# A change to a kernel

A Trainium2 kernel in raw Bass. Each change is traced through the code before it is run; then its result is given, and at the end why.

## The inputs

From the reference program:

~~~python
D_MODEL = 1024
BATCH = 1
SEQ = 1024
DEPTH = 1
GRID_W = 64
CONV_W = 512
CONV_K = 3
N_HEADS = 8
HEAD_DIM = 64
ATTN_W = N_HEADS * HEAD_DIM
WIN_R = 8
WIN_C = 16
Q_ROWS = 8
Q_COLS = 16
K_COLS = 32
N_CBLK = GRID_W // Q_COLS
NEG_INF = -1e30
N_BRANCH = 2
PROJ_W = 3 * CONV_W + 3 * ATTN_W + N_BRANCH * D_MODEL
N_EXPERTS = 32
TOP_K = 4
D_EXPERT = D_MODEL
SWIGLU_ALPHA = 1.702
SWIGLU_LIMIT = 7.0
MOE_BLOCK = 128
NORM_EPS = 1e-6
kernel_name = "hybrid_shortconv_natten_moe_block"
_drawn_inputs = setup_inputs
def setup_inputs(seed: int = 0) -> dict:
    key = jax.random.key(seed)
    ks = jax.random.split(key, 20)
    f32 = jnp.float32
    nrm = lambda k, shape, scale: jax.random.normal(k, shape, f32) * scale
    L, D, E, F = DEPTH, D_MODEL, N_EXPERTS, D_EXPERT
    return {
        'x': nrm(ks[0], (BATCH, SEQ, D), 1.0),
        'norm_mix': 1.0 + nrm(ks[1], (L, D), 0.01),
        'w_in': nrm(ks[2], (L, D, PROJ_W), D ** -0.5),
        'conv_w': nrm(ks[3], (L, CONV_K, CONV_W), CONV_K ** -0.5),
        'w_out_conv': nrm(ks[4], (L, CONV_W, D), CONV_W ** -0.5),
        'q_norm': 1.0 + nrm(ks[5], (L, HEAD_DIM), 0.01),
        'k_norm': 1.0 + nrm(ks[6], (L, HEAD_DIM), 0.01),
        'rpb': nrm(ks[7], (L, N_HEADS, 2 * WIN_R - 1, 2 * WIN_C - 1), 0.02),
        'w_out_attn': nrm(ks[8], (L, ATTN_W, D), ATTN_W ** -0.5),
        'w_o': nrm(ks[9], (L, D, D), D ** -0.5),
        'norm_ffn': 1.0 + nrm(ks[10], (L, D), 0.01),
        'w_router': nrm(ks[11], (L, D, E), D ** -0.5),
        'b_router': nrm(ks[12], (L, E), 0.01),
        'w_gate': nrm(ks[13], (L, E, D, F), D ** -0.5),
        'b_gate': nrm(ks[14], (L, E, F), 0.01),
        'w_up': nrm(ks[15], (L, E, D, F), D ** -0.5),
        'b_up': nrm(ks[16], (L, E, F), 0.01),
        'w_down': nrm(ks[17], (L, E, F, D), F ** -0.5),
        'b_down': nrm(ks[18], (L, E, D), 0.01),
    }
def setup_inputs(seed=0):
    import zlib
    import numpy as np
    out = dict(_drawn_inputs(seed))
    spreads = {}
    factors = {'q_norm': 7.264,
     'k_norm': 8.0,
     'rpb': 17.458,
     'b_gate': 8.0,
     'b_up': 21.606,
     'b_down': 8.0}
    for name, (base, spread) in spreads.items():
        noise = np.random.default_rng([zlib.crc32(name.encode()), seed]).standard_normal(out[name].shape)
        drawn = base * np.exp(spread * noise) if base else spread * noise
        out[name] = __import__('jax').numpy.asarray(drawn.astype(out[name].dtype))
    for name, factor in factors.items():
        out[name] = (out[name] * factor).astype(out[name].dtype)
    return out
~~~

## The kernel

This version passes the check below. Parts that the changes do not touch are left out, as marked.

~~~python
from contextlib import ExitStack
import numpy as np
import concourse.bass as bass
from concourse import mybir
F32 = mybir.dt.float32
F32R = mybir.dt.float32r
BF16 = mybir.dt.bfloat16
I32 = mybir.dt.int32
U32 = mybir.dt.uint32
ALU = mybir.AluOpType
ACT = mybir.ActivationFunctionType
AX = mybir.AxisListType
P = 128
D = 1024
S = 1024
KT = D // P
TT = S // P
CONV = 512
HEADS, HD = 8, 64
GRID_W, ROWS = 64, S // 64
WIN_R, WIN_C = 8, 16
QR, QC = 8, 16
# ... lines 23 to 28 left out
E, TOPK = 32, 4
SLOTS = 160
PICKS = 2 * P
MAX_PASSES = E + S * TOPK // SLOTS
NT = MAX_PASSES + 4
DUMMY = S
ROWS_OUT = S + 2 * P
EPS = 1e-6
LIMIT, ALPHA = 7.0, 1.702
GU_CHUNKS = 8
D_CHUNKS = 4
# ... lines 40 to 46 stand in the diff
WIN = 15 * 63 + 48
def layout(np_inputs):
    a = {k: np.asarray(v) for k, v in np_inputs.items()}
    cols = lambda v: np.ascontiguousarray(v.reshape(-1, P).T)
    pad = np.zeros((HEADS, 23, 63), np.float32)
# ... lines 52 to 56 left out
    return {
# ... lines 58 to 63 left out
        "w_gate": a["w_gate"][0], "b_gate": a["b_gate"][0], "w_up": a["w_up"][0], "b_up": a["b_up"][0],
# ... lines 65 to 82 left out
def build(nc, A, out):
    ctx = ExitStack()
    with ctx:
        def sem(name):
            return ctx.enter_context(nc.semaphore(name))
        def sb(name, shape, dt=F32, where=ctx):
            return where.enter_context(nc.sbuf_tensor(name, shape, dt))
        psum = ctx.enter_context(nc.psum_tensor("psum", [P, 8 * 512], F32))
        bank = [psum[:, 512 * i:512 * i + 512] for i in range(8)]
        h2_rows = nc.dram_tensor("h2_rows", [ROWS_OUT, D], F32).ap()
        bias_parts = nc.dram_tensor("bias_parts", [3, 3, E, D], BF16).ap()
# ... lines 94 to 96 left out
        ring_lo = sb("ring_lo", [P, NSLOT, CH], F32R, where=parts)
        parts.close()
        ring = sb("ring", [P, NSLOT, CH])
# ... lines 100 to 104 left out
        wr = sb("wr", [P, KT, E])
        nmix = sb("nmix", [P, KT])
# ... lines 107 to 127 left out
        hT = sb("hT", [P, KT, S], where=mix)
# ... lines 129 to 135 left out
        ra, rb_ = ring[:, MSLOT, :], ring[:, MSLOT + 1, :]
# ... lines 137 to 143 left out
        bias_in = vb[:, 0, 0:2, :].rearrange("p a n -> p (a n)")[:, 0:3 * QD]
        bias_rest = vb[:, 1, 0:2, :].rearrange("p a n -> p (a n)")[:, 0:3 * QD]
        bias_bf = [vb[:, 2 + i // 2, 2 * (i % 2), :].bitcast(BF16)[:, 0:3 * QD] for i in range(3)]
# ... lines 147 to 158 left out
        h2T = [hT[:, 0, :].rearrange("p (k t) -> p k t", k=KT), hT[:, 1, :].rearrange("p (k t) -> p k t", k=KT)]
# ... lines 160 to 163 left out
        h_lo = sb("h_lo", [P, KT, S], F32R, where=gates)
        sb("qkT_place", [P, 8, S], where=gates)
        h_hi = sb("h_hi", [P, KT, S], F32R, where=gates)
        sb("ypre_oT_place", [P, 8, S], where=gates)
        sb("masks_place", [P, 6, KEYS], BF16, where=gates)
        gate_hi = sb("gate_hi", [P, 2 * D], F32R, where=gates)
        gates.close()
# ... lines 171 to 181 stand in the diff
        st = sb("st", [P, D], where=moe)
        gtb = sb("gtb", [P, QD], where=moe)
        utb = sb("utb", [P, QD], where=moe)
        stb = sb("stb", [P, QD], where=moe)
        ys = sb("ys", [P, D], where=moe)
        ysb = sb("ysb", [P, QD], where=moe)
        brow_gu = sb("brow_gu", [3, 2 * D], BF16, where=moe)
        brow_d = sb("brow_d", [3, D], BF16, where=moe)
        pick = sb("pick", [P, TT, PICKS], BF16, where=moe)
        slot_col = sb("slot_col", [P, TT, 1], where=moe)
        base = sb("base", [P, 1], where=moe)
        islot = sb("islot", [P, 12], where=moe)
        itmp = sb("itmp", [P, 4, 2], where=moe)
        gsum = sb("gsum", [P, 2], where=moe)
        idx_new = sb("idx_new", [P, 2], U32, where=moe)
        idx_cur = sb("idx_cur", [P, 2], U32, where=moe)
        gate_cur = sb("gate_cur", [P, 2], where=moe)
        rows_new = sb("rows_new", [P, 4], where=moe)
        rows_next = sb("rows_next", [P, 4], where=moe)
        rows_cur = sb("rows_cur", [P, 4], where=moe)
        warm = sb("warm", [P, 1], where=moe)
# ... lines 203 to 210 left out
        routed_bf = sb("routed_bf", [P, TT * E], BF16, where=route)
        before = sb("before", [P, TT + 1, E], where=route)
        npass = sb("npass", [P, E], where=route)
        scan = sb("scan", [P, 2, 16 + E], where=route)
        pexc = sb("pexc", [P, E], where=route)
# ... lines 216 to 223 stand in the diff
        pool_c = sem("pool_c")
        zero_out = sem("zero_out")
        x_in = [sem(f"x_in{i}") for i in range(2)]
        w_in = [sem(f"w_in{i}") for i in range(MSLOT)]
        w_used = sem("w_used")
        xsq = sem("xsq"); xvar = sem("xvar"); xrs = sem("xrs"); xnorm = sem("xnorm")
        xtr = sem("xtr"); xev = sem("xev")
        proj = sem("proj")
        qsq = sem("qsq"); qred = sem("qred"); qvar = sem("qvar"); qrs = sem("qrs"); qnorm = sem("qnorm"); qtr = sem("qtr"); qev = sem("qev")
        gain_ok = sem("gain_ok"); gain_in = sem("gain_in")
        vev = sem("vev"); v_moved = sem("v_moved")
        win_in = sem("win_in"); bias_ok = sem("bias_ok")
        sc = sem("sc"); smin = sem("smin"); sexp = sem("sexp"); sinv = sem("sinv"); snorm = sem("snorm")
        ptr = sem("ptr"); pev = sem("pev"); pvd = sem("pvd"); oev = sem("oev")
        uev = sem("uev"); cmul = sem("cmul"); cconv = sem("cconv"); bmul = sem("bmul")
        mtile = sem("mtile"); msig = sem("msig"); h_hi_ok = sem("h_hi_ok"); h_lo_ok = sem("h_lo_ok"); gate_hi_ok = sem("gate_hi_ok"); gate_lo_ok = sem("gate_lo_ok"); mmul = sem("mmul"); mixd = sem("mixd")
        e_mm = sem("e_mm"); xe_in = [sem(f"xe_in{i}") for i in range(2)]; e_x1 = sem("e_x1"); e_sq = sem("e_sq"); e_var = sem("e_var"); e_rs = sem("e_rs")
        e_xn = sem("e_xn"); e_tr = sem("e_tr"); e_ht = sem("e_ht"); e_lg = sem("e_lg"); e_lc = sem("e_lc"); e_mx = sem("e_mx"); e_ix = sem("e_ix")
# ... lines 242 to 249 stand in the diff
        g_xtr = sem("g_xtr"); g_xhi = sem("g_xhi"); g_xlo = sem("g_xlo")
        g_base = sem("g_base"); g_col = sem("g_col"); g_pick = sem("g_pick"); g_imm = sem("g_imm"); g_ich = sem("g_ich"); g_rows = sem("g_rows")
        g_shift = sem("g_shift"); g_copy = sem("g_copy"); g_free = sem("g_free")
        g_gat = sem("g_gat"); g_gatb = sem("g_gatb"); g_sc = sem("g_sc"); g_scb = sem("g_scb")
        held = sem("held")
        items = []
        wk = A["w_in"].rearrange("(k p) n -> p k n", p=P)
        for c0 in (2048, 1536, 2560):
            for kh in range(2):
                items.append([(wk[:, 4 * kh:4 * kh + 4, c0:c0 + 512], 0, 4, 512)])
# ... lines 260 to 268 left out
        for k2 in range(4):
            items.append([(wo[:, 2 * k2:2 * k2 + 2, :], 0, 2, D)])
# ... lines 271 to 275 left out
        IT_CONV, IT_MERGE, IT_WO = 6, 14, 30
        def item_view(n, off, k, w):
            return ring[:, n % MSLOT, off:off + k * w].rearrange("p (k n) -> p k n", k=k)
# ... lines 279 to 283 left out
        def unit(n):
            h, b = n // 8, n % 8
            rb, cb = b // 4, b % 4
            return h, rb, cb, 3 * rb + COL_VAR[cb]
        def q_evacs(n):
# ... lines 289 to 295 stand in the diff
        block = ctx.enter_context(nc.Block())
        @block.sync
        def _(e):
            for dst, src in ((nmix[:, :], A["nmix"]), (convw[:, :], A["convw"]),
                             (gain[:, :], A["qkgain"]), (br_row[:, :], A["b_r"]),
                             (wr[:, :, :], A["w_r"].rearrange("(k p) n -> p k n", p=P)),
                             (masks[:, :, :], A["masks"].rearrange("p (v n) -> p v n", v=6))):
                e.dma_start(dst, src).then_inc(consts_in, 16)
            e.dma_start(xt[0], A["x"][0:P, :]).then_inc(x_in[0], 16)
            e.dma_start(xt[1], A["x"][P:2 * P, :]).then_inc(x_in[1], 16)
            def load_item(n):
                if n >= MSLOT:
                    e.wait_ge(w_used, n - MSLOT + 1)
                for src, off, k, w in items[n]:
                    e.dma_start(item_view(n, off, k, w), src).then_inc(w_in[n % MSLOT], 16)
            load_item(0)
            load_item(1)
            for j, b in enumerate(("b_gate", "b_up", "b_down")):
                e.dma_start(bias_in[:, QD * j:QD * j + QD], A[b].rearrange("e (s n) -> (e s) n", s=4)).then_inc(bias_ld, 16)
# ... lines 315 to 320 left out
            for dst in (out, h2_rows):
                for r in (S, S + P):
                    e.dma_start(dst[r:r + P, :], oT[:, 0, :]).then_inc(zero_out, 16)
# ... lines 324 to 326 left out
            for i in range(3):
                for j in range(3):
                    e.dma_start(bias_parts[j, i, :, :].rearrange("e (s n) -> (e s) n", s=4), bias_bf[i][:, QD * j:QD * j + QD]).then_inc(bias_st, 16)
# ... lines 330 to 337 left out
            for t in range(TT):
                if t == 0:
                    e.wait_ge(oev, units)
                    e.wait_ge(mixd, 16)
                    e.dma_start(gain_row, A["nffn"].to_broadcast([P, D])).then_inc(gain_in, 16)
# ... lines 343 to 347 left out
                e.dma_start(h2_rows[P * t:P * t + P, :], xn[t % 2]).then_inc(h2_out[t % 2], 16)
                if t + 2 < TT:
                    e.wait_ge(x1_out[t % 2], 16 * (t // 2 + 1))
                    e.dma_start(xe[t % 2], A["x"][P * (t + 2):P * (t + 3), :]).then_inc(xe_in[t % 2], 16)
            wg = A["w_gate"].rearrange("e (k p) n -> p e k n", p=P)
# ... lines 353 to 383 stand in the diff
                exn = e.value_load(table[0:1, bass.ds(p + 1, 1)], min_val=0, max_val=E - 1)
# ... lines 385 to 397 stand in the diff
                load_down(n_loop, 8 + c, c, exl)
            hold(e, g_d, 2 * n_loop + 2)
            load_bias_d(exl)
            e.wait_ge(zero_out, 64)
            e.wait_ge(x1_out[0], 16 * TT // 2)
            e.wait_ge(x1_out[1], 16 * TT // 2)
        @block.gpsimd
        def _(e):
            e.sem_inc(g_free, 1)
# ... lines 407 to 438 left out
            for h in range(HEADS):
# ... lines 440 to 443 left out
                for v in range(6):
                    rb, cv = v // 3, v % 3
                    r0, c0 = (4, 0)[rb], (16, 8, 0)[cv]
                    if h:
                        e.wait_ge(smin, 8 * (h - 1) + LAST_USE[v] + 1)
                    e.tensor_tensor(bias[:, v, :].rearrange("p (r c) -> p r c", r=KR),
                                    masks[:, v, :].rearrange("p (r c) -> p r c", r=KR),
                                    win[:, r0:r0 + KR, c0:c0 + KC], ALU.subtract).then_inc(bias_ok, 1)
# ... lines 452 to 460 left out
            n_loop = e.value_load(table[0:1, 2 * NT:2 * NT + 1], min_val=1, max_val=MAX_PASSES)
            def pick_tokens(n, first):
                hold(e, g_col, n + 1)
                if not first:
                    hold(e, g_imm, n)
                for t in range(TT):
                    e.tensor_scalar(pick[:, t, :], iota_bf[:, :], slot_col[:, t, :], None, ALU.is_equal).then_inc(g_pick, 1)
            def gather(n, first):
                hold(e, g_rows, n + 1)
                if not first:
                    hold(e, g_xtr, n)
# ... lines 472 to 475 left out
            def scatter(n1):
                hold(e, g_y, 2 * n1 + 2)
# ... lines 478 to 481 left out
            def scattered(n):
                hold(e, g_sc, 16 * n)
                hold(e, g_scb, 16 * n)
# ... lines 485 to 491 left out
            with e.Fori(0, n_loop) as p:
# ... lines 493 to 498 left out
                e.sem_inc(g_free, 1)
            scatter(n_loop)
            scattered(n_loop)
            e.sem_inc(g_free, 1)
            scatter(n_loop + 1)
            scattered(n_loop + 1)
        @block.scalar
        def _(e):
            e.sem_inc(g_warm, 1)
            e.sem_inc(g_y, 2)
# ... lines 509 to 519 left out
            def transposed(n):
                e.wait_ge(qtr, n + 1)
                g, t = n // TT, n % TT
                src = bank[2 + n % 2][:, :].rearrange("p (h t) -> p h t", h=4)
                if g == 0:
                    e.activation(qkT[:, 0:4, P * t:P * t + P], src, ACT.Copy, scale=gain[:, 0:1]).then_inc(qev, 1)
                else:
                    for i in range(2):
                        rb, r = (2 * t + i) // QR, (2 * t + i) % QR
                        dst = qkT[:, 4:8, 512 * rb:512 * rb + 512].rearrange("p h (b q) -> p h b q", b=4)[:, :, :, QC * r:QC * r + QC]
                        ins = e.activation(dst, src[:, :, GRID_W * i:GRID_W * i + GRID_W].rearrange("p h (b c) -> p h b c", b=4),
                                           ACT.Copy, scale=gain[:, 1:2])
                        ins.then_inc(qev, 1)
# ... lines 533 to 536 left out
            for t in range(TT):
# ... lines 538 to 541 left out
                e.activation(vnat[:, t, :], bank[n % 2][:, :], ACT.Copy).then_inc(vev, 1)
# ... lines 543 to 548 left out
            def probs_out(n):
# ... lines 550 to 552 left out
                e.activation(probT[n % 2], bank[4 + n % 2][:, 0:KEYS], ACT.Copy).then_inc(pev, 1)
            un = 0
            for m in range(24):
                j, part, hf = m // 6, (m % 6) // 2, m % 2
                if part == 0:
# ... lines 558 to 560 left out
                    e.activation(u[j % 2][:, 512 * hf:512 * hf + 512], bank[m % 2][:, :], ACT.Copy).then_inc(uev, 1)
# ... lines 562 to 567 left out
            def round_gate_weights(d):
# ... lines 569 to 571 left out
                e.activation(gate_hi[:, :], ring[:, (IT_MERGE + 2 * d) % MSLOT, :], ACT.Copy).then_inc(gate_hi_ok, 1)
            round_gate_weights(0)
            e.wait_ge(oev, units)
            for k in range(KT):
                e.activation(h_hi[:, k, :], hT[:, k, :], ACT.Copy).then_inc(h_hi_ok, 1)
# ... lines 577 to 588 left out
                if t:
                    e.wait_ge(e_sq, t)
                e.activation(junk_e, xe[t % 2], ACT.Square, accum_out=ss[:, t:t + 1]).then_inc(e_sq, 1)
            e.wait_ge(f_dv, 1)
# ... lines 593 to 609 stand in the diff
                    e.activation(stb[:, :], gtb[:, :], ACT.Sigmoid, scale=ALPHA)
                e.activation(st[:, :], gt[:, :], ACT.Sigmoid, scale=ALPHA).then_inc(g_sig, 1)
            def act_rows(n, hb):
# ... lines 613 to 620 stand in the diff
                e.wait_ge(g_d, 2 * n1 + 1)
                e.activation(ys[:, 0:512], bank[4][:, :], ACT.Copy, scale=gate_cur[:, 0:1]).then_inc(g_y, 1)
                with e.If(hb > 0):
                    e.activation(ysb[:, :], bank[7][:, 0:QD], ACT.Copy, scale=gate_cur[:, 1:2])
# ... lines 625 to 635 stand in the diff
            with e.Fori(0, n_loop) as p:
                hb = e.value_load(table[0:1, bass.ds(p + NT, 1)], min_val=0, max_val=1)
# ... lines 638 to 664 stand in the diff
            e.wait_ge(consts_in, 16 * (NCONST - 1))
            e.tensor_scalar(gain[:, 1:2], gain[:, 1:2], -float(HD) ** -0.5, None, ALU.mult).then_inc(gain_ok, 1)
            def x_evac(t):
                e.wait_ge(xtr, t + 1)
# ... lines 669 to 672 left out
            e.sem_inc(g_shift, 1)
# ... lines 674 to 691 left out
            e.tensor_tensor(row_step[:, 1:2], quarter[:, 3:4], row_base[:, 1:2], ALU.subtract).then_inc(rows_ok, 1)
            for t in range(TT):
                e.wait_ge(xsq, t + 1)
                e.tensor_scalar(var[:, t:t + 1], ss[:, t:t + 1], 1.0 / D, EPS, ALU.mult, ALU.add).then_inc(xvar, 1)
# ... lines 696 to 703 left out
            e.tensor_tensor(bias_rest, bias_in, bias_bf[0], ALU.subtract).then_inc(bias_dv, 1)
# ... lines 705 to 707 left out
            e.tensor_tensor(bias_rest, bias_rest, bias_bf[1], ALU.subtract).then_inc(bias_dv, 1)
# ... lines 709 to 738 left out
            def attn_out(n):
# ... lines 740 to 744 left out
                dst = oT[h0:h0 + HD, h // 2, :].rearrange("p (r c) -> p r c", c=GRID_W)
                e.tensor_copy(dst[:, QR * rb:QR * rb + QR, QC * cb:QC * cb + QC],
# ... lines 747 to 777 left out
            def rest_of_gate_weights(d):
                e.wait_ge(gate_hi_ok, d + 1)
                slot = ring[:, (IT_MERGE + 2 * d) % MSLOT, :]
                e.tensor_tensor(ring_lo[:, (IT_MERGE + 2 * d) % MSLOT, :], slot, gate_hi[:, :].bitcast(F32), ALU.subtract).then_inc(gate_lo_ok, 1)
            rest_of_gate_weights(0)
            e.wait_ge(proj, 3 * TT + 24)
            for k in range(KT):
                e.wait_ge(h_hi_ok, k + 1)
                e.tensor_tensor(h_lo[:, k, :], hT[:, k, :], h_hi[:, k, :].bitcast(F32), ALU.subtract).then_inc(h_lo_ok, 1)
# ... lines 787 to 812 left out
            for t in range(TT):
# ... lines 814 to 819 left out
                e.tensor_scalar(var[:, t:t + 1], ss[:, t:t + 1], 1.0 / D, EPS, ALU.mult, ALU.add).then_inc(e_var, 1)
# ... lines 821 to 836 left out
            def link(ins):
                chain[0] += 1
                ins.then_inc(f_dve, 1)
# ... lines 840 to 846 left out
            e.tensor_tensor(ev[:, :, :], top_v[:, :, 0:TOPK], top_v[:, :, 0:1].to_broadcast([P, TT, TOPK]), ALU.subtract).then_inc(f_dv, 1)
# ... lines 848 to 872 left out
            link(e.tensor_tensor(pexc[:, :], pinc, npass[:, :], ALU.subtract))
# ... lines 874 to 888 left out
            e.sem_inc(table_ok, 1)
# ... lines 890 to 903 left out
            link(e.tensor_tensor(r3[0], r3[3], rows_bf[:, :, :, 3], ALU.subtract))
            link(e.tensor_copy(rows_bf[:, :, :, 4], r3[0]))
            link(e.tensor_tensor(rows_bf[:, :, :, 5], r3[0], rows_bf[:, :, :, 4], ALU.subtract))
            e.sem_inc(f_done, 1)
            n_loop = e.value_load(table[0:1, 2 * NT:2 * NT + 1], min_val=1, max_val=MAX_PASSES)
            def row_numbers(n):
# ... lines 910 to 918 left out
                e.tensor_tensor(itmp[:, 2, :], itmp[:, 0, :], unit_row[:, :], ALU.mult)
                e.tensor_tensor(itmp[:, 3, :], itmp[:, 1, :], row_base[:, :], ALU.add)
                e.tensor_tensor(rows_new[:, 2:4], gsum[:, :], i6[:, :, 5], ALU.add).then_inc(g_ich, 1)
                e.wait_ge(g_ich, k + 3)
# ... lines 923 to 937 stand in the diff
                else:
                    e.tensor_scalar(base[:, :], base[:, :], float(-SLOTS), None, ALU.add).then_inc(g_base, 1)
                    e.wait_ge(g_pick, TT * n)
                e.wait_ge(g_base, n + 1)
                e.tensor_scalar(slot_col[:, :, :], slot_of[:, :, bass.ds(ex, 1)], base[:, 0:1], None, ALU.add).then_inc(g_col, 1)
            def evacuate(n, hb):
                e.wait_ge(g_gu, 2 * n + 1)
                e.tensor_scalar(gt[:, :], psum[:, 0:D], LIMIT, None, ALU.min).then_inc(g_ev, 1)
                with e.If(hb > 0):
                    e.tensor_scalar(gtb[:, :], bank[6][:, 0:QD], LIMIT, None, ALU.min)
                    e.tensor_scalar(utb[:, :], bank[6][:, QD:2 * QD], LIMIT, -LIMIT, ALU.min, ALU.max)
                e.wait_ge(g_gu, 2 * n + 2)
                e.tensor_scalar(ut[:, :], psum[:, D:2 * D], LIMIT, -LIMIT, ALU.min, ALU.max).then_inc(g_ev, 1)
            def swiglu(n, hb):
                hold(e, g_sig, n + 1)
                with e.If(hb > 0):
                    e.tensor_tensor(stb[:, :], gtb[:, :], stb[:, :], ALU.mult)
                e.tensor_tensor(st[:, :], gt[:, :], st[:, :], ALU.mult).then_inc(g_mul, 1)
                hold(e, g_mul, n + 1)
                with e.If(hb > 0):
# ... lines 958 to 967 stand in the diff
                e.tensor_copy(idx_cur[:, :], rows_cur[:, 0:2])
                e.tensor_copy(gate_cur[:, :], rows_cur[:, 2:4]).then_inc(g_shift, 1)
                if not last:
                    e.wait_ge(g_shift, n + 2)
                    e.tensor_copy(rows_cur[:, :], rows_next[:, :]).then_inc(g_copy, 1)
                    e.wait_ge(g_copy, 2 * n + 3)
                    e.wait_ge(g_rows, n + 3)
                    e.tensor_copy(rows_next[:, :], rows_new[:, :]).then_inc(g_copy, 1)
            ex0 = e.value_load(table[0:1, 0:1], min_val=0, max_val=E - 1)
            ex1 = e.value_load(table[0:1, 1:2], min_val=0, max_val=E - 1)
            ex2 = e.value_load(table[0:1, 2:3], min_val=0, max_val=E - 1)
            slots_of(0, ex0, True)
            row_numbers(0)
# ... lines 981 to 995 stand in the diff
            with e.Fori(0, n_loop) as p:
# ... lines 997 to 1032 stand in the diff
                if t >= 2:
                    e.wait_ge(xev, 2 * (t - 1))
                for k in range(KT):
                    i = e.transpose(bank[4 + 2 * (t % 2) + k // 4][:, P * (k % 4):P * (k % 4) + P], xt[t % 2][:, P * k:P * k + P], ident[:, :])
                i.then_inc(xtr, 1)
            for t in range(TT):
                x_transpose(t)
            def q_transpose(n):
# ... lines 1041 to 1043 left out
                for i in range(4):
                    ins = e.transpose(bank[2 + n % 2][:, P * i:P * i + P], qn[n % 2][:, P * i:P * i + P], ident[:, :])
                ins.then_inc(qtr, 1)
            for g in range(3):
                for t in range(TT):
# ... lines 1049 to 1056 left out
                    for k in range(KT):
                        if k % 4 == 0:
                            wait_item(e, 2 * g + k // 4)
                        ins = e.matmul(bank[n % 2][:, :], hT[:, k, P * t:P * t + P], item_view(2 * g + k // 4, 0, 4, 512)[:, k % 4, :],
                                       start=(k == 0), stop=(k == KT - 1))
                    ins.then_inc(proj, 1)
# ... lines 1063 to 1065 left out
                e.sem_inc(w_used, 2)
# ... lines 1067 to 1078 left out
            def prob_transpose(n):
# ... lines 1080 to 1082 left out
                for i in range(3):
                    ins = e.transpose(bank[4 + n % 2][:, P * i:P * i + P], prob[n % 2][:, P * i:P * i + P], ident[:, :])
                ins.then_inc(ptr, 1)
            def weighted(n):
# ... lines 1087 to 1093 left out
                for i in range(3):
                    ins = e.matmul(bank[6 + n % 2][h0:h0 + HD, 0:P], vb[:, cb, rb + i, HD * h:HD * h + HD],
                                   probT[n % 2][:, P * i:P * i + P], start=(i == 0), stop=(i == 2))
                ins.then_inc(pvd, 1)
            un = 0
            for m in range(24):
# ... lines 1100 to 1108 left out
                for k in range(KT):
                    ins = e.matmul(bank[m % 2][:, :], wv[:, k, :], hT[:, k, 512 * hf:512 * hf + 512], start=(k == 0), stop=(k == KT - 1))
                ins.then_inc(proj, 1)
                if (part, hf) in ((1, 1), (2, 1)):
                    e.wait_ge(proj, 3 * TT + m + 1)
                    e.sem_inc(w_used, 1)
# ... lines 1115 to 1124 left out
            for n in range(16):
# ... lines 1126 to 1139 left out
                for g, src in enumerate((ypre, oT)):
                    for k in range(4):
                        ins = e.matmul(bank[b0 + 2 + g][:, :], item_view(IT_MERGE + 2 * d + 1, 512 * g, 4, P)[:, k, :], src[:, k, cols],
                                       start=(k == 0), stop=(k == 3))
                    ins.then_inc(mtile, 1)
                e.wait_ge(gate_lo_ok, d + 1)
                for g in range(2):
                    for k in range(KT):
                        if n == 0 and g == 0:
                            e.wait_ge(h_lo_ok, k + 1)
                        at = 1024 * g + P * k
                        w_up, w_rest = gate_hi[:, at:at + P], ring_lo[:, (IT_MERGE + 2 * d) % MSLOT, at:at + P]
                        e.matmul(bank[b0 + g][:, :], w_up, h_hi[:, k, cols], start=(k == 0), stop=False)
                        e.matmul(bank[b0 + g][:, :], w_up, h_lo[:, k, cols], start=False, stop=False)
                        ins = e.matmul(bank[b0 + g][:, :], w_rest, h_hi[:, k, cols], start=False, stop=(k == KT - 1))
                    ins.then_inc(mtile, 1)
                if hf == 1:
                    e.wait_ge(mtile, 4 * n + 4)
                    e.sem_inc(w_used, 2)
            def h2_transpose(t):
# ... lines 1160 to 1162 left out
                for k in range(KT):
                    ins = e.transpose(bank[4 + k // 4][:, P * (k % 4):P * (k % 4) + P], xn[t % 2][:, P * k:P * k + P], ident[:, :])
                ins.then_inc(e_tr, 1)
            def router(t):
# ... lines 1167 to 1169 left out
                dst = bank[6 + t % 2][:, 0:E]
                for k in range(KT):
                    e.matmul(dst, h2T[t % 2][:, k, :], wr[:, k, :], start=(k == 0), stop=False)
                e.matmul(dst, ones_row[0:1, :], br_row[0:1, :], start=False, stop=True).then_inc(e_lg, 1)
            for t in range(TT):
# ... lines 1175 to 1178 left out
                for i in range(2):
                    for k in range(KT):
                        if t == 0 and i == 0 and k % 2 == 0:
                            wait_item(e, IT_WO + k // 2)
                        ins = e.matmul(bank[2 * (t % 2) + i][:, :], mixedT[:, k, P * t:P * t + P],
                                       item_view(IT_WO + k // 2, 0, 2, D)[:, k % 2, 512 * i:512 * i + 512], start=(k == 0), stop=(k == KT - 1))
                    ins.then_inc(e_mm, 1)
# ... lines 1186 to 1190 left out
            e.sem_inc(w_used, 4)
# ... lines 1192 to 1202 left out
            n_loop = e.value_load(table[0:1, 2 * NT:2 * NT + 1], min_val=1, max_val=MAX_PASSES)
            gu_bias = brow_gu[:, :].rearrange("i (j n) -> i j n", j=2)
            def slot_rows(n, ex, first):
                e.wait_ge(g_pick, TT * n + TT)
                if not first:
                    e.wait_ge(g_rows, n)
                for b in range(2):
                    for t in range(TT):
                        ins = e.matmul(bank[7][:, PICKS + 6 * b:PICKS + 6 * b + 6], pick[:, t, P * b:P * b + P],
                                       rows_bf[:, t, bass.ds(ex, 1), :].rearrange("p e c -> p (e c)"), start=(t == 0), stop=(t == TT - 1))
                ins.then_inc(g_imm, 1)
            def rows_transpose(n, first):
                e.wait_ge(g_gat, 16 * n + 16)
                e.wait_ge(g_gatb, 16 * n + 16)
                if not first:
                    e.wait_ge(g_ev, 2 * n)
                for k in range(KT):
                    e.transpose(bank[k // 4][:, P * (k % 4):P * (k % 4) + P], xg[:, P * k:P * k + P], ident[:, :])
# ... lines 1221 to 1241 stand in the diff
                if b:
                    for j in range(4):
                        e.matmul(bank[6][QT * j:QT * j + QT, :].rearrange("p (g n) -> p g n", g=2), ones_bf[0:3, 0:QT],
                                 gu_bias[:, :, QD * j:QD * j + QD], start=False, stop=True)
                for i in range(4):
                    ins = e.matmul(bank[i][:, :], ones_bf[0:3, :], brow_gu[:, 512 * i:512 * i + 512], start=False, stop=True)
                    if i % 2 == 1:
                        ins.then_inc(g_gu, 1)
            def act_transpose(n, hb):
                e.wait_ge(g_act, n + 1)
                hold(e, g_y, 2 * n + 2)
                with e.If(hb > 0):
                    for i in range(2):
                        e.transpose(bank[7][:, P * i:P * i + P], utb[:, P * i:P * i + P], ident[:, :])
                for k in range(KT):
# ... lines 1257 to 1273 stand in the diff
                if b:
                    for j in range(4):
                        e.matmul(bank[7][QT * j:QT * j + QT, 0:QD], ones_bf[0:3, 0:QT], brow_d[:, QD * j:QD * j + QD], start=False, stop=True)
                for h in range(2):
                    e.matmul(bank[4 + h][:, :], ones_bf[0:3, :], brow_d[:, 512 * h:512 * h + 512], start=False, stop=True).then_inc(g_d, 1)
            ex0 = e.value_load(table[0:1, 0:1], min_val=0, max_val=E - 1)
            ex1 = e.value_load(table[0:1, 1:2], min_val=0, max_val=E - 1)
            hb0 = e.value_load(table[0:1, NT:NT + 1], min_val=0, max_val=1)
# ... lines 1282 to 1288 stand in the diff
                gate_up_bias(0, True)
            with e.If(hb0 < 1):
                for k in range(GU_CHUNKS):
                    gate_up(0, k, k, False)
                gate_up_bias(0, False)
            rows_transpose(1, False)
            with e.Fori(0, n_loop) as p:
                hb = e.value_load(table[0:1, bass.ds(p + NT, 1)], min_val=0, max_val=1)
                hbn = e.value_load(table[0:1, bass.ds(p + (NT + 1), 1)], min_val=0, max_val=1)
                ex2 = e.value_load(table[0:1, bass.ds(p + 2, 1)], min_val=0, max_val=E - 1)
                def gate_up_first(b):
                    for k in range(3):
                        gate_up(p, 8 + k, k, b)
                def gate_up_rest(b):
# ... lines 1303 to 1309 stand in the diff
                    for c in range(D_CHUNKS):
                        down(p, 16 + c, c, b)
                        if c == 0:
# ... lines 1313 to 1319 stand in the diff
                    gate_up_first(False)
                act_transpose(p, hb)
                with e.If(hbn > 0):
# ... lines 1323 to 1329 stand in the diff
                    down_all(False)
            hbe = e.value_load(table[0:1, bass.ds(n_loop + NT, 1)], min_val=0, max_val=1)
            def down_last(b):
                for c in range(D_CHUNKS):
# ... lines 1334 to 1340 stand in the diff
                down_last(False)
_INPUTS = ["x", "nmix", "w_in", "convw", "w_oc", "qkgain", "windows", "w_oa", "w_o", "nffn", "w_r", "b_r",
           "w_gate", "b_gate", "w_up", "b_up", "w_down", "b_down"]
def kernel(**inputs):
    import concourse.bacc as _bacc
# ... lines 1346 to 1352 left out
    out = nc.dram_tensor("out_rows", [ROWS_OUT, D], F32, kind="ExternalOutput").ap()
    build(nc, aps, out)
    r = _run(nc, [{f"in_{n}": arrays[n] for n in _INPUTS + ["masks"]}], core_ids=[0])
    return r.results[0]["out_rows"][:S].reshape(1, S, D)
~~~

## The check

Each version is built for the chip and then run in the instruction-level simulator with its race detector on. The run must end, and the outputs must be finite and agree with the reference within bounds. A version can fail by a data race, a semaphore race, a deadlock, NaN or inf, wrong values, a read of memory that it has not written, or a refusal by the build. The simulator fills memory that was never written with NaN and refuses most reads of bytes that still belong to an earlier tile.

## Change 1, to the kernel above

~~~diff
--- before.py
+++ after.py
@@ -40,7 +40,6 @@
 PASS_CHUNKS = GU_CHUNKS + D_CHUNKS
 CH = 2048
 NSLOT = 6
-SPLIT = 4
 QD = 256
 QT = 32
 MSLOT = 4
@@ -171,11 +170,9 @@
         moe = ExitStack()
         xg = sb("xg", [P, D], where=moe)
         xgb = sb("xgb", [P, QD], where=moe)
-        xT_hi = sb("xT_hi", [P, KT, P], F32R, where=moe)
-        xT_lo = sb("xT_lo", [P, KT, P], F32R, where=moe)
+        xT = sb("xT", [P, KT, P], where=moe)
         xTb = sb("xTb", [P, 2, P], where=moe)
-        aT_hi = sb("aT_hi", [P, KT, P], F32R, where=moe)
-        aT_lo = sb("aT_lo", [P, KT, P], F32R, where=moe)
+        aT = sb("aT", [P, KT, P], where=moe)
         aTb = sb("aTb", [P, 2, P], where=moe)
         gt = sb("gt", [P, D], where=moe)
         ut = sb("ut", [P, D], where=moe)
@@ -216,8 +213,7 @@
         pass_e = sb("pass_e", [P, 4, E], where=route)
         pass_c = sb("pass_c", [P, 8], where=route)
         route.close()
-        w_hi = sb("w_hi", [P, SPLIT, CH], F32R, where=moe)
-        w_lo = sb("w_lo", [P, SPLIT, CH], F32R, where=moe)
+        ring_b = sb("ring_b", [P, PASS_CHUNKS - NSLOT, CH], where=moe)
         moe.close()
         consts_in = sem("consts_in")
         made = sem("made")
@@ -242,8 +238,8 @@
         x1_out = [sem(f"x1_out{i}") for i in range(2)]; h2_out = [sem(f"h2_out{i}") for i in range(2)]
         f_dve = sem("f_dve"); f_dv = sem("f_dv"); f_exp = sem("f_exp"); f_pe = sem("f_pe"); f_bf = sem("f_bf"); f_col = sem("f_col"); f_row = sem("f_row"); f_done = sem("f_done"); table_ok = sem("table_ok")
         bias_ld = sem("bias_ld"); bias_dv = sem("bias_dv"); bias_st = sem("bias_st"); rows_ok = sem("rows_ok")
-        g_w = [sem(f"g_w{i}") for i in range(NSLOT)]
-        g_warm = sem("g_warm"); g_hi = sem("g_hi"); g_lo = sem("g_lo"); g_chunk = sem("g_chunk")
+        g_w = [sem(f"g_w{i}") for i in range(PASS_CHUNKS)]
+        g_warm = sem("g_warm"); g_chunk = sem("g_chunk")
         g_bgu = sem("g_bgu"); g_bd = sem("g_bd")
         g_gu = sem("g_gu"); g_ev = sem("g_ev"); g_sig = sem("g_sig"); g_mul = sem("g_mul"); g_act = sem("g_act")
         g_atr = sem("g_atr"); g_ahi = sem("g_ahi"); g_alo = sem("g_alo"); g_d = sem("g_d"); g_y = sem("g_y")
@@ -289,7 +285,9 @@
             return n + max(0, n - TT)
         LAST_USE = [0, 2, 3, 4, 6, 7]
         def chunk_at(p, c0):
-            return 12 * p + c0, c0 % NSLOT, c0 % SPLIT, 2 * p + c0 // NSLOT
+            return 12 * p + c0, c0 % PASS_CHUNKS, p + c0 // PASS_CHUNKS
+        def chunk_of(slot):
+            return ring[:, slot, :] if slot < NSLOT else ring_b[:, slot - NSLOT, :]
         def hold(e, s, value):
             e.wait_ge(s, value)
             e.sem_inc(held, 1)
@@ -353,31 +351,30 @@
             wu = A["w_up"].rearrange("e (k p) n -> p e k n", p=P)
             wd = A["w_down"].rearrange("e (k p) n -> p e k n", p=P)
             def load_gate_up(p, c0, k, ex):
-                _, slot, _, _ = chunk_at(p, c0)
+                _, slot, _ = chunk_at(p, c0)
                 for j, w in enumerate((wg, wu)):
                     src = w[:, bass.ds(ex, 1), k:k + 1, :].rearrange("p e k n -> p (e k n)")
-                    e.dma_start(ring[:, slot, D * j:D * j + D], src).then_inc(g_w[slot], 16)
+                    e.dma_start(chunk_of(slot)[:, D * j:D * j + D], src).then_inc(g_w[slot], 16)
             def load_down(p, c0, c, ex):
-                _, slot, _, _ = chunk_at(p, c0)
+                _, slot, _ = chunk_at(p, c0)
                 for j in range(2):
                     src = wd[:, bass.ds(ex, 1), 2 * c + j:2 * c + j + 1, :].rearrange("p e k n -> p (e k n)")
-                    e.dma_start(ring[:, slot, D * j:D * j + D], src).then_inc(g_w[slot], 16)
+                    e.dma_start(chunk_of(slot)[:, D * j:D * j + D], src).then_inc(g_w[slot], 16)
             def load_bias_gu(ex):
                 e.dma_start(brow_gu[:, :].rearrange("i (j n) -> i j n", j=2),
                             bias_parts[0:2, :, bass.ds(ex, 1), :].rearrange("j i e n -> i j (e n)")).then_inc(g_bgu, 16)
             def load_bias_d(ex):
                 e.dma_start(brow_d[:, :], bias_parts[2, :, bass.ds(ex, 1), :].rearrange("i e n -> i (e n)")).then_inc(g_bd, 16)
             def room(p, c0):
-                hold(e, g_chunk, 12 * p + (c0 - NSLOT + 1))
+                hold(e, g_chunk, 12 * p + (c0 + 1))
             e.wait_ge(w_used, NI)
             e.wait_ge(table_ok, 1)
             n_loop = e.value_load(table[0:1, 2 * NT:2 * NT + 1], min_val=1, max_val=MAX_PASSES)
             ex0 = e.value_load(table[0:1, 0:1], min_val=0, max_val=E - 1)
-            for k in range(NSLOT):
-                load_gate_up(0, k, k, ex0)
-            load_bias_gu(ex0)
-            for k in range(NSLOT, GU_CHUNKS):
-                room(0, k)
+            for k in range(GU_CHUNKS):
+                if k == NSLOT:
+                    load_bias_gu(ex0)
+                    e.wait_ge(f_done, 1)
                 load_gate_up(0, k, k, ex0)
             with e.Fori(0, n_loop) as p:
                 ex = e.value_load(table[0:1, bass.ds(p, 1)], min_val=0, max_val=E - 1)
@@ -385,13 +382,13 @@
                 for k in range(GU_CHUNKS):
                     room(p, 8 + k)
                     load_gate_up(p, 8 + k, k, exn)
-                    if k == 6:
-                        load_bias_gu(exn)
+                hold(e, g_gu, 2 * p + 2)
+                load_bias_gu(exn)
                 for c in range(D_CHUNKS):
                     room(p, 16 + c)
                     load_down(p, 16 + c, c, ex)
-                    if c == 0:
-                        load_bias_d(ex)
+                hold(e, g_d, 2 * p + 2)
+                load_bias_d(ex)
             exl = e.value_load(table[0:1, bass.ds(n_loop, 1)], min_val=0, max_val=E - 1)
             for c in range(D_CHUNKS):
                 room(n_loop, 8 + c)
@@ -593,17 +590,10 @@
             e.activation(ev[:, :, :], ev[:, :, :], ACT.Exp).then_inc(f_exp, 1)
             e.wait_ge(table_ok, 1)
             n_loop = e.value_load(table[0:1, 2 * NT:2 * NT + 1], min_val=1, max_val=MAX_PASSES)
-            def round_weights(p, c0, fresh):
-                at, slot, hs, uses = chunk_at(p, c0)
-                if not fresh:
-                    e.wait_ge(g_chunk, at - SPLIT + 1)
-                e.wait_ge(g_w[slot], 32 * uses + 32)
-                e.activation(w_hi[:, hs, :], ring[:, slot, :], ACT.Copy).then_inc(g_hi, 1)
             def round_rows(n):
                 e.wait_ge(g_xtr, n + 1)
                 e.activation(xTb[:, :, :].rearrange("p i t -> p (i t)"), bank[2][:, 0:PICKS], ACT.Copy)
-                for i in range(2):
-                    e.activation(xT_hi[:, 4 * i:4 * i + 4, :], bank[i][:, :].rearrange("p (k t) -> p k t", k=4), ACT.Copy).then_inc(g_xhi, 1)
+                e.activation(xT[:, 0:4, :], bank[0][:, :].rearrange("p (k t) -> p k t", k=4), ACT.Copy).then_inc(g_xhi, 1)
             def sigmoid(n, hb):
                 hold(e, g_ev, 2 * n + 2)
                 with e.If(hb > 0):
@@ -613,8 +603,7 @@
                 hold(e, g_atr, n + 1)
                 with e.If(hb > 0):
                     e.activation(aTb[:, :, :].rearrange("p i t -> p (i t)"), bank[7][:, 0:PICKS], ACT.Copy)
-                for i in range(2):
-                    e.activation(aT_hi[:, 4 * i:4 * i + 4, :], bank[4 + i][:, :].rearrange("p (k t) -> p k t", k=4), ACT.Copy).then_inc(g_ahi, 1)
+                e.activation(aT[:, 0:4, :], bank[4][:, :].rearrange("p (k t) -> p k t", k=4), ACT.Copy).then_inc(g_ahi, 1)
             def y_out(n1, hb):
                 e.wait_ge(g_free, n1 + 1)
                 e.wait_ge(g_shift, n1 + 1)
@@ -625,11 +614,7 @@
                 e.wait_ge(g_d, 2 * n1 + 2)
                 e.activation(ys[:, 512:D], bank[5][:, :], ACT.Copy, scale=gate_cur[:, 0:1]).then_inc(g_y, 1)
             e.wait_ge(f_done, 1)
-            for k in range(SPLIT):
-                round_weights(0, k, True)
             round_rows(0)
-            for k in range(SPLIT, GU_CHUNKS):
-                round_weights(0, k, False)
             hb0 = e.value_load(table[0:1, NT:NT + 1], min_val=0, max_val=1)
             sigmoid(0, hb0)
             round_rows(1)
@@ -638,27 +623,16 @@
                 hbn = e.value_load(table[0:1, bass.ds(p + (NT + 1), 1)], min_val=0, max_val=1)
                 e.wait_ge(g_warm, 1 + p)
                 e.activation(warm[:, :], half[:, 0:1], ACT.Sigmoid).then_inc(g_warm, 1)
-                for k in range(3):
-                    round_weights(p, 8 + k, False)
                 with e.If(p > 0):
                     hbl = e.value_load(table[0:1, bass.ds(p + (NT - 1), 1)], min_val=0, max_val=1)
                     y_out(p, hbl)
-                round_weights(p, 8 + 3, False)
                 act_rows(p, hb)
-                for k in range(4, GU_CHUNKS):
-                    round_weights(p, 8 + k, False)
-                for c in range(3):
-                    round_weights(p, 16 + c, False)
                 sigmoid(p + 1, hbn)
-                round_weights(p, 16 + 3, False)
                 round_rows(p + 2)
             hbl = e.value_load(table[0:1, bass.ds(n_loop + (NT - 1), 1)], min_val=0, max_val=1)
             hbe = e.value_load(table[0:1, bass.ds(n_loop + NT, 1)], min_val=0, max_val=1)
-            for c in range(3):
-                round_weights(n_loop, 8 + c, False)
             y_out(n_loop, hbl)
             act_rows(n_loop, hbe)
-            round_weights(n_loop, 8 + 3, False)
             y_out(n_loop + 1, hbe)
         @block.vector
         def _(e):
@@ -923,15 +897,9 @@
                 e.tensor_tensor(rows_new[:, 0:2], itmp[:, 2, :], itmp[:, 3, :], ALU.add)
                 e.tensor_tensor(idx_new[:, :], itmp[:, 2, :], itmp[:, 3, :], ALU.add).then_inc(g_rows, 1)
                 e.sem_inc(g_ich, 1)
-            def rest_of_weights(p, c0):
-                at, slot, hs, _ = chunk_at(p, c0)
-                e.wait_ge(g_hi, at + 1)
-                e.tensor_tensor(w_lo[:, hs, :], ring[:, slot, :], w_hi[:, hs, :].bitcast(F32), ALU.subtract).then_inc(g_lo, 1)
             def rest_of_rows(n):
-                e.wait_ge(g_xhi, 2 * n + 2)
-                for i in range(2):
-                    e.tensor_tensor(xT_lo[:, 4 * i:4 * i + 4, :], bank[i][:, :].rearrange("p (k t) -> p k t", k=4),
-                                    xT_hi[:, 4 * i:4 * i + 4, :].bitcast(F32), ALU.subtract).then_inc(g_xlo, 1)
+                e.wait_ge(g_xtr, n + 1)
+                e.tensor_copy(xT[:, 4:8, :], bank[1][:, :].rearrange("p (k t) -> p k t", k=4)).then_inc(g_xlo, 1)
             def slots_of(n, ex, first):
                 if first:
                     e.memset(base[:, :], 0.0).then_inc(g_base, 1)
@@ -958,10 +926,8 @@
                     e.scalar_tensor_tensor(out=utb[:, :], in0=utb[:, :], scalar=1.0, in1=stb[:, :], op0=ALU.add, op1=ALU.mult)
                 e.scalar_tensor_tensor(out=ut[:, :], in0=ut[:, :], scalar=1.0, in1=st[:, :], op0=ALU.add, op1=ALU.mult).then_inc(g_act, 1)
             def rest_of_act(n):
-                e.wait_ge(g_ahi, 2 * n + 2)
-                for i in range(2):
-                    e.tensor_tensor(aT_lo[:, 4 * i:4 * i + 4, :], bank[4 + i][:, :].rearrange("p (k t) -> p k t", k=4),
-                                    aT_hi[:, 4 * i:4 * i + 4, :].bitcast(F32), ALU.subtract).then_inc(g_alo, 1)
+                e.wait_ge(g_atr, n + 1)
+                e.tensor_copy(aT[:, 4:8, :], bank[5][:, :].rearrange("p (k t) -> p k t", k=4)).then_inc(g_alo, 1)
             def shift_rows(n, last):
                 e.wait_ge(g_free, n + 2)
                 e.wait_ge(g_copy, 2 * n + 2)
@@ -981,15 +947,11 @@
             e.wait_ge(g_rows, 1)
             e.tensor_copy(rows_cur[:, :], rows_new[:, :]).then_inc(g_copy, 1)
             slots_of(1, ex1, False)
-            for k in range(SPLIT):
-                rest_of_weights(0, k)
             rest_of_rows(0)
             row_numbers(1)
             e.wait_ge(g_rows, 2)
             e.tensor_copy(rows_next[:, :], rows_new[:, :]).then_inc(g_copy, 1)
             slots_of(2, ex2, False)
-            for k in range(SPLIT, GU_CHUNKS):
-                rest_of_weights(0, k)
             hb0 = e.value_load(table[0:1, NT:NT + 1], min_val=0, max_val=1)
             evacuate(0, hb0)
             rest_of_rows(1)
@@ -997,36 +959,21 @@
                 hb = e.value_load(table[0:1, bass.ds(p + NT, 1)], min_val=0, max_val=1)
                 hbn = e.value_load(table[0:1, bass.ds(p + (NT + 1), 1)], min_val=0, max_val=1)
                 exn = e.value_load(table[0:1, bass.ds(p + 3, 1)], min_val=0, max_val=E - 1)
-                for k in range(2):
-                    rest_of_weights(p, 8 + k)
                 swiglu(p, hb)
-                for k in range(2, 4):
-                    rest_of_weights(p, 8 + k)
                 rest_of_act(p)
-                for k in range(4, 6):
-                    rest_of_weights(p, 8 + k)
                 row_numbers(p + 2)
                 slots_of(p + 3, exn, False)
-                for k in range(6, GU_CHUNKS):
-                    rest_of_weights(p, 8 + k)
-                for c in range(2):
-                    rest_of_weights(p, 16 + c)
                 evacuate(p + 1, hbn)
-                rest_of_weights(p, 16 + 2)
                 rest_of_rows(p + 2)
-                rest_of_weights(p, 16 + 3)
                 shift_rows(p, False)
             hbe = e.value_load(table[0:1, bass.ds(n_loop + NT, 1)], min_val=0, max_val=1)
-            for c in range(2):
-                rest_of_weights(n_loop, 8 + c)
             swiglu(n_loop, hbe)
-            rest_of_weights(n_loop, 8 + 2)
             rest_of_act(n_loop)
-            rest_of_weights(n_loop, 8 + 3)
             shift_rows(n_loop, True)
         @block.tensor
         def _(e):
             e.sem_inc(g_d, 2)
+            e.sem_inc(g_chunk, PASS_CHUNKS)
             e.wait_ge(made, 1)
             def x_transpose(t):
                 e.wait_ge(xnorm, t + 1)
@@ -1221,21 +1168,16 @@
                 for i in range(2):
                     ins = e.transpose(bank[2][:, P * i:P * i + P], xgb[:, P * i:P * i + P], ident[:, :])
                 ins.then_inc(g_xtr, 1)
-            def product(dst, hi, lo, w_up, w_rest, start, stop):
-                e.matmul(dst, hi, w_up, start=start, stop=False)
-                e.matmul(dst, hi, w_rest, start=False, stop=False)
-                return e.matmul(dst, lo, w_up, start=False, stop=stop)
             def gate_up(p, c0, k, b):
-                at, slot, hs, _ = chunk_at(p, c0)
-                e.wait_ge(g_lo, at + 1)
+                _, slot, uses = chunk_at(p, c0)
+                hold(e, g_w[slot], 32 * uses + 32)
                 if b:
-                    pair = ring[:, slot, :].rearrange("p (g n) -> p g n", g=2)
+                    pair = chunk_of(slot).rearrange("p (g n) -> p g n", g=2)
                     for j in range(4):
                         e.matmul(bank[6][QT * j:QT * j + QT, :].rearrange("p (g n) -> p g n", g=2), xTb[:, k % 2, QT * (k // 2):QT * (k // 2) + QT],
                                  pair[:, :, QD * j:QD * j + QD], start=(k == 0), stop=False)
                 for i in range(4):
-                    ins = product(bank[i][:, :], xT_hi[:, k, :], xT_lo[:, k, :], w_hi[:, hs, 512 * i:512 * i + 512], w_lo[:, hs, 512 * i:512 * i + 512],
-                                  k == 0, False)
+                    ins = e.matmul(bank[i][:, :], xT[:, k, :], chunk_of(slot)[:, 512 * i:512 * i + 512], start=(k == 0), stop=False)
                 ins.then_inc(g_chunk, 1)
             def gate_up_bias(n, b):
                 hold(e, g_bgu, 16 * n + 16)
@@ -1257,17 +1199,17 @@
                     ins = e.transpose(bank[4 + k // 4][:, P * (k % 4):P * (k % 4) + P], ut[:, P * k:P * k + P], ident[:, :])
                 ins.then_inc(g_atr, 1)
             def down(p, c0, c, b):
-                at, slot, hs, _ = chunk_at(p, c0)
-                e.wait_ge(g_lo, at + 1)
+                _, slot, uses = chunk_at(p, c0)
+                hold(e, g_w[slot], 32 * uses + 32)
                 for k in (2 * c, 2 * c + 1):
                     off = D * (k % 2)
                     if b:
                         for j in range(4):
                             e.matmul(bank[7][QT * j:QT * j + QT, 0:QD], aTb[:, k % 2, QT * (k // 2):QT * (k // 2) + QT],
-                                     ring[:, slot, off + QD * j:off + QD * j + QD], start=(k == 0), stop=False)
+                                     chunk_of(slot)[:, off + QD * j:off + QD * j + QD], start=(k == 0), stop=False)
                     for h in range(2):
                         at0 = off + 512 * h
-                        ins = product(bank[4 + h][:, :], aT_hi[:, k, :], aT_lo[:, k, :], w_hi[:, hs, at0:at0 + 512], w_lo[:, hs, at0:at0 + 512], k == 0, False)
+                        ins = e.matmul(bank[4 + h][:, :], aT[:, k, :], chunk_of(slot)[:, at0:at0 + 512], start=(k == 0), stop=False)
                 ins.then_inc(g_chunk, 1)
             def down_bias(n, b):
                 hold(e, g_bd, 16 * n + 16)
@@ -1282,7 +1224,8 @@
             slot_rows(0, ex0, True)
             rows_transpose(0, True)
             slot_rows(1, ex1, False)
-            e.wait_ge(g_xlo, 2)
+            e.wait_ge(g_xhi, 1)
+            e.wait_ge(g_xlo, 1)
             with e.If(hb0 > 0):
                 for k in range(GU_CHUNKS):
                     gate_up(0, k, k, True)
@@ -1303,7 +1246,7 @@
                     for k in range(3, GU_CHUNKS):
                         gate_up(p, 8 + k, k, b)
                         if k == 4:
-                            e.wait_ge(g_ahi, 2 * p + 2)
+                            e.wait_ge(g_ahi, p + 1)
                             slot_rows(p + 2, ex2, False)
                     gate_up_bias(p + 1, b)
                 def down_all(b):
@@ -1313,7 +1256,8 @@
                             rows_transpose(p + 2, False)
                     down_bias(p, b)
                 e.wait_ge(g_ev, 2 * p + 2)
-                e.wait_ge(g_xlo, 2 * p + 4)
+                e.wait_ge(g_xhi, p + 2)
+                e.wait_ge(g_xlo, p + 2)
                 with e.If(hbn > 0):
                     gate_up_first(True)
                 with e.If(hbn < 1):
@@ -1323,7 +1267,9 @@
                     gate_up_rest(True)
                 with e.If(hbn < 1):
                     gate_up_rest(False)
-                e.wait_ge(g_alo, 2 * p + 2)
+                hold(e, g_rows, p + 3)
+                hold(e, g_ahi, p + 1)
+                hold(e, g_alo, p + 1)
                 with e.If(hb > 0):
                     down_all(True)
                 with e.If(hb < 1):
@@ -1334,7 +1280,8 @@
                     down(n_loop, 8 + c, c, b)
                 down_bias(n_loop, b)
             act_transpose(n_loop, hbe)
-            e.wait_ge(g_alo, 2 * n_loop + 2)
+            hold(e, g_ahi, n_loop + 1)
+            hold(e, g_alo, n_loop + 1)
             with e.If(hbe > 0):
                 down_last(True)
             with e.If(hbe < 1):
~~~

### Trace

1. The hunks in order.
   - `SPLIT` goes.
   - SBUF: `xT_hi/xT_lo` become `xT` (fp32), `aT_hi/aT_lo` become `aT`, and `w_hi/w_lo` become `ring_b` (6 chunks, after `route.close()`).
   - Semaphores: `g_w` grows from 6 to 12; `g_hi`, `g_lo` go.
   - `chunk_at` is now modulo 12; `chunk_of` is new.
   - Sync: loads, `room`, the `f_done` wait, `brow_gu`/`brow_d` reload waits.
   - Scalar: no `round_weights`; it copies banks 0 and 4.
   - Vector: no `rest_of_weights`; it copies banks 1 and 5.
   - Tensor: `g_chunk` starts at 12; single fp32 matmuls; holds on `g_w`, `g_rows`, `g_ahi`, `g_alo`.

2. Space. `xT_lo` and `aT_lo` free 8 KiB. `w_hi` plus `w_lo` were 2 x 4 x 2048 x 4 = 64 KiB; `ring_b` is 6 x 2048 x 4 = 48 KiB. The footprint shrinks. Semaphores rise by 4 net; the printed ones stay under the 256 on the core, of which some are reserved.

3. Slots and `g_w`. The preload fills slots 0..7 with gate/up of pass 0. Trip p=0: c0=8..11 use slots 8..11 with uses 0, c0=12..15 use slots 0..3 with uses 1, and c0=16..19 use slots 4..7 with uses 1. Trip p=1: c0=8 is slot 8 with uses 1, its second load. The tail `8 + c` at `n_loop` is slots 8..11 with uses n_loop. Each load adds 32, so `hold(e, g_w[slot], 32 * uses + 32)` asks for the full count of both DMAs. Does a partial increment of the following load fill it? No: that load is behind `room`, which follows the reading matmul.

4. `room(p, c0)` asks for 12p+c0+1, and `e.sem_inc(g_chunk, PASS_CHUNKS)` supplies 12, so 12p+c0-11 chunks must be consumed. The slot's previous chunk has index 12p+c0-12, the same count exactly. At p=0, c0=8 asks for 9 and passes on the initial 12; c0=12 asks for 13, one chunk consumed, chunk 0. At p=1, c0=8 asks for 21, nine consumed, index 8. The increment is on the last matmul of the chunk; the Trainium skill's TensorE page says matmuls complete in program order, so all readers are done, the bank 6 ones included.

5. Reuse of the route area. `ring_b` lies over `npass`, `scan`, `pexc` and others. Is slot 6 loaded while they are live? `if k == NSLOT:` places `e.wait_ge(f_done, 1)` before slot 6; slots 8..11 follow it on the same sequencer. `e.sem_inc(f_done, 1)` comes after the last printed `link`. The waiting part of `link` is left out. The old `w_hi` write over this area also began after `f_done`, but that alone does not cover the moved addresses. The mix buffers' places are left out as well, so an overlap between shifted moe/route tensors and a late mix DMA cannot be traced; this stays a residual risk.

6. `brow_gu` reload: `hold(e, g_gu, 2 * p + 2)`. `gate_up_bias(p)` brings `g_gu` to 2p+2 on its last reader. Deadlock? PE needs `g_bgu` of 16(p+1)+16 in `gate_up_bias(p + 1)`; sync reaches that load after rooms needing at most 12p+4 chunks consumed, all from before trip p or its preload. It closes.

7. `brow_d` reload: `hold(e, g_d, 2 * p + 2)`. `g_d` starts at 2, and `down_bias(p-1)` makes it 2p+2. At p=0 it passes. The down loads ask for 12p+5+c consumed, at most 12p+8, the total at the start of the trip. Closed, as is the printed tail with `2 * n_loop + 2`.

8. Row operands. `rows_transpose(n)` writes banks 0, 1, 2 and raises `g_xtr`. Scalar reads banks 2 and 0, Vector reads bank 1: different banks, so no collision between them. `g_xhi` and `g_xlo` now rise once per n. PE waits 1 and 1 first, then p+2 and p+2 for rows p+1. Both match. Does writing `xT` for rows p+2 overtake reads by gate_up of p+1? `g_xtr` p+3 comes from transposes behind those matmuls on PE. `xTb` is issued before the `g_xhi` activation on Scalar, a strict FIFO; its bytes are complete by that increment.

9. Activation operands. `act_transpose(n)` waits `g_act` n+1 and `g_y` 2n+2, then writes banks 4, 5, 7. Scalar copies bank 4 (and 7), Vector copies bank 5. The holds on `g_ahi` p+1 and `g_alo` p+1 before `down_all` cover both the values and the banks. Overwriting `aT` follows `g_atr` p+1, hence follows down of p-1.

10. Bank 7 has three users. Removing the `g_lo` waits removed an indirect order between the Vector engine's row numbers and PE's `down` into bank 7. Is it replaced? `hold(e, g_rows, p + 3)` follows `row_numbers(p + 2)`. At `k == 4`, `g_ahi` p+1 ends Scalar's read of bank 7 before `slot_rows(p + 2)` writes it. `act_transpose(p)` comes after `g_act` p+1, and on Vector `row_numbers(p + 1)` precedes that swiglu. Closed.

11. Does the new `g_rows` hold make a cycle? Row numbers p+2 need `g_imm` p+3, raised in `gate_up_rest` ahead of the hold, and Vector first passes `rest_of_act(p)`, needing only `g_atr` p+1. `slot_rows(p + 2)` needs picks from `slots_of(p+2)`, done on the previous trip. Lines 910 to 918 are left out; their earlier position relative to gather and copies is unchanged. `rows_transpose(p + 2)` needs gather p+2, free once `g_rows` is p+3 and `g_xtr` p+2, and `g_ev` 2p+4, whose `g_gu` 2p+4 has already been raised. No cycle shows.

12. Vector neighbours after removal. `swiglu(p)` follows `g_sig`, which follows `g_ev`, so its reads of `gt`, `ut`, `utb` are semaphore-covered. `evacuate(p+1)` overwrites `ut` and `utb` only after `g_gu` at least 2p+3, behind PE's act transposes. `base` is changed in `slots_of(p + 3)` after `g_imm` p+3, which implies the last column operation completed. On Scalar, `y_out(p)` still waits `g_d`, and PE's next writes to 4, 5, 7 wait `g_y`.

13. Operand legality and values. Both matmul operands are fp32, 128 x 128 against 128 x 512, into one bank; the kernel already multiplies `xTb` with fp32 `ring`. `start=(k == 0)` on each bank, bias matmuls end the group. `xT[:, 4:8, :]` from bank 1 matches k//4, and the same holds for `aT`. The fp32 product replaces a split one, so accuracy is not reduced by dropping a term. The PSUM reads are fp32 to fp32 SBUF.

14. Weighing. No fault appears in the counts, the bank order or the waits. The riskiest new access is the DMA into `ring_b` over the route tensors, closed on the printed lines by `e.wait_ge(f_done, 1)` before slot 6, and on reuse by `room`. What remains open is the 8 KiB shift against mix buffers whose places are left out; a data race there is the likeliest failure. The forecast is that the version passes.

Verdict before the run: it passes the check (chance of passing: 80 in 100).

### Result

The version passed the check. It also gave the right result on a Trainium2 chip.

## Why change 1 passed

A near version failed with a data race:

~~~text
PsumBankConflict: PSUM bank conflict (core 0): PE WRITE(psum) and the earlier DVE READ(psum) both use PSUM bank 7, partitions 0-31, and nothing orders them: the earlier instruction is DVE instruction #806 and engine PE is only synchronized with DVE instructions through #805.
Prior Instruction I-3406 : DVE TensorCopy wait:S[g_imm]>=R[DVE_tmp_3371] out=[dt.float32@islot_set:[[12, 128], [1, 12]]] in=[dt.float32@psum_set+3840:[[4096, 128], [1, 12]]]  update:S[g_ich]++1
[cut]
~~~

From that version to this one:

~~~diff
--- before.py
+++ after.py
@@ -1268,4 +1268,5 @@
                 with e.If(hbn < 1):
                     gate_up_rest(False)
+                hold(e, g_rows, p + 3)
                 hold(e, g_ahi, p + 1)
                 hold(e, g_alo, p + 1)
~~~

The likeliest break was PSUM bank 7. `row_numbers(p + 2)` has the Vector engine read it from column `PICKS` = 256 (offset 3840 = 7 x 512 + 256). `down_all(True)` then has PE write columns 0 to 255, the `j` = 0 piece on partitions 0-31. The columns are disjoint, but the message and the PSUM page both guard bank by partition group, not address.

In the old kernel `down` waited `g_lo` for chunks 16 to 19 of the pass. Vector raised those counts after `row_numbers(p + 2)`, so the wait also covered the bank 7 read. The change removes `g_lo`. Its `g_alo` wait reaches only `rest_of_act(p)`, which Vector issues just before `row_numbers(p + 2)`.

`hold(e, g_rows, p + 3)` restores the order, since `g_rows` rises at the end of `row_numbers(p + 2)`. The near version lacked exactly this line. Its report names a DVE TensorCopy into `islot` that waits on `g_imm`, with PE synchronized only through #805, the instruction before it. The PE instruction is not printed; it is likely the `down_all(True)` write, which fits partitions 0-31.

The rule comes from the message, and the PSUM page states it for the chip. The near version on the chip: not run.

The trace in hindsight. The forecast was right. Step 10 decided it: it saw that dropping the `g_lo` waits removed an indirect order on bank 7 and named `hold(e, g_rows, p + 3)` as its replacement. Recounted: `g_lo` for chunk 12p+16 came after `row_numbers(p + 2)`, and `g_rows` p+3 belongs to that same call. Steps 3, 4, 6 and 7 also recount correctly. 

Step 5 rested on left-out buffer places and on the unprinted part of `link`; step 11 rested partly on the unprinted start of `row_numbers`. The pass settles both doubts for the checker. The right result on the chip is consistent with that but does not by itself prove the order.

To carry over. When a change removes a per-chunk semaphore handshake between two engines, list every other access it ordered by position, above all reads of the same PSUM bank at different columns, and find the wait that now covers each one.
